# A change to a kernel

A Trainium2 kernel in Tile. Each change is traced through the code before it is run; then its result is given, and at the end why.

## The inputs

From the reference program:

~~~python
D_MODEL = 1024
BATCH = 1
SEQ = 1024
DEPTH = 1
DEC_BATCH = 1
DEC_SEQ = 64
PAST_LEN = 2048
CHUNK = 64
GDN_HEADS = 4
GDN_DK = 128
GDN_DV = 128
GDN_CONV = 4
GDN_QKV = GDN_HEADS * (2 * GDN_DK + GDN_DV)
GDN_BLOCK = CHUNK
MLP_HEADS = 4
MLP_HEAD_DIM = 64
MLP_WIDTH = MLP_HEADS * MLP_HEAD_DIM
MLP_CHUNK = 128
SWA_HEADS = 4
SWA_KV_HEADS = 2
SWA_GROUP = SWA_HEADS // SWA_KV_HEADS
SWA_HEAD_DIM = 64
WINDOW = 128
SWA_BACK = WINDOW // CHUNK
SWA_SCALE = SWA_HEAD_DIM ** -0.5
MIX_WIDTH = GDN_HEADS * GDN_DV + MLP_WIDTH + SWA_HEADS * SWA_HEAD_DIM
D_FF = -(-8 * D_MODEL // (3 * 256)) * 256
IN_SIZES = (GDN_QKV, GDN_HEADS * GDN_DV, GDN_HEADS, GDN_HEADS, MLP_WIDTH, MLP_WIDTH,
            SWA_HEADS * SWA_HEAD_DIM, SWA_KV_HEADS * SWA_HEAD_DIM, SWA_KV_HEADS * SWA_HEAD_DIM)
IN_COLS = sum(IN_SIZES)
EPS = 1e-6
kernel_name = 'hybrid_gdn_gmlp_swa_stream_step'
_first_inputs = setup_inputs
_narrow_inputs = setup_inputs
~~~

The reference program's inputs, by name, type and shape:

~~~text
x_prompt: float32 [1, 1024, 1024]
x_sample: float32 [1, 64, 1024]
cache_swa_k: float32 [1, 1, 128, 2, 64]
cache_swa_v: float32 [1, 1, 128, 2, 64]
state_gdn: float32 [1, 1, 4, 128, 128]
state_gdn_conv: float32 [1, 1, 3, 1536]
norm1_g: float32 [1, 1024]
w_in: float32 [1, 1024, 3080]
gdn_conv_w: float32 [1, 4, 1536]
gdn_a_log: float32 [1, 4]
gdn_dt_bias: float32 [1, 4]
gdn_norm_g: float32 [1, 128]
mlp_ln_g: float32 [1, 4, 64]
mlp_ln_b: float32 [1, 4, 64]
mlp_ws: float32 [1, 4, 128, 128]
mlp_bs: float32 [1, 4, 128]
swa_q_norm_g: float32 [1, 64]
swa_k_norm_g: float32 [1, 64]
swa_sinks: float32 [1, 4]
w_out: float32 [1, 1024, 1024]
norm2_g: float32 [1, 1024]
ffn_w_gate: float32 [1, 1024, 2816]
ffn_w_up: float32 [1, 1024, 2816]
ffn_w_down: float32 [1, 2816, 1024]
~~~

## The kernel

This version passes the check below. Parts that the changes do not touch are left out, as marked.

~~~python
from contextlib import ExitStack
import concourse.bass as bass
import concourse.tile as tile
from concourse import mybir
from concourse._compat import with_exitstack
F32 = mybir.dt.float32
F32R = mybir.dt.float32r
BF16 = mybir.dt.bfloat16
U32 = mybir.dt.uint32
AF = mybir.ActivationFunctionType
ALU = mybir.AluOpType
AX = mybir.AxisListType
PSUM = bass.MemoryType.PSUM
EPS = 1e-6
SEGS = ((0, 384, 0), (384, 384, 0), (768, 256, 64))
NQKV, NIN, DM, DFF = 1536, 3080, 1024, 2816
GELU_A = 0.044715
GELU_B = 0.7978845608028654
C_ID, C_INCL, C_GT, C_LE, C_ONE, C_IP, C_NEG, C_MSK = 0, 128, 192, 320, 448, 576, 640, 704
C_HP = C_MSK + 6 * 64
C_TOT = C_HP + 2
def constants():
# ... lines 23 to 29 left out
    c[:, C_ID:C_ID + 128] = p == q
    c[:, C_INCL:C_INCL + 64] = r <= i
    c[:, C_GT:C_GT + 128] = same & (p > q)
    c[:, C_LE:C_LE + 128] = same & (p <= q)
    c[:, C_ONE:C_ONE + 128] = 1.0
    c[:, C_IP:C_IP + 64] = r == i
    c[:, C_NEG:C_NEG + 64] = np.where(r > i, -30000.0, 0.0)
    for n in range(6):
# ... lines 38 to 40 left out
    c[:, C_HP:C_HP + 2] = (p // 64) == np.arange(2)[None, :]
    return c
@with_exitstack
def hybrid_step(ctx, tc, x_prompt, x_sample, cache_k, cache_v, st_gdn, st_conv, norm1_g, w_in, conv_w, a_log,
# ... lines 45 to 47 left out
    V, A, G, T, SP = nc.vector, nc.scalar, nc.gpsimd, nc.tensor, nc.sync
    pass
    ctx.enter_context(nc.allow_non_contiguous_dma(reason="small parameter vectors"))
    def pool(name, side, bufs=1, **k):
        st = ExitStack()
        p = st.enter_context(tc.tile_pool(name=name, bufs=bufs, side=side, reuse_waits="tile", **k))
        return p, st
    cp, _cp = pool("const", "left")
    wp, _wp = pool("wts", "left")
    op2, _op2 = pool("outs2", "left")
    op1, _op1 = pool("outs1", "left")
    gp, _gp = pool("gdn", "left")
    pp = ctx.enter_context(tc.tile_pool(name="ps", bufs=1, space=PSUM))
    xp, _xp = pool("xt", "right")
    mp, _mp = pool("mix", "right")
    def sb(p, shape, tag, dt=F32, bufs=None):
        return p.tile(shape, dt, tag=tag, name=tag, bufs=bufs)
    def ax():
        return pp.tile([128, 512], F32, tag="ax", name="ax", bufs=6)
    def mmb():
        return pp.tile([128, 512], F32, tag="mm", name="mm", bufs=2)
    def acopy(out, in_, scale=1.0):
        return A.activation(out=out, in_=in_, func=AF.Copy, scale=scale)
    def stt(out, in0, s, in1, op0, op1):
        return V.scalar_tensor_tensor(out=out, in0=in0, scalar=s, in1=in1, op0=op0, op1=op1)
    def tt(out, in0, in1, op):
        return V.tensor_tensor(out=out, in0=in0, in1=in1, op=op)
    def mm(out, lhsT, rhs, start=True, stop=True):
        return T.matmul(out, lhsT, rhs, start=start, stop=stop)
    def bc(ap, shape):
        return ap.to_broadcast(shape)
    class Weights:
        def __init__(self):
            self.src, self.free, self.raw, self.got = [], [], {}, {}
            self.nd = self.ns = 0
        def slots(self, p, n, tag):
            self.free += [(p, f"{tag}{i}") for i in range(n)]
        def add(self, a, b, parts):
            self.src.append((a, b, parts))
            return len(self.src) - 1
        def load(self):
            i = self.nd
            a, b, parts = self.src[i]
            r = sb(wp, [128, 1056], "wr", bufs=3)
            v = r[:, :a * b].rearrange("p (a b) -> p a b", a=a)
            for lo, hi, k0, k1, c0, c1, s in parts:
                SP.dma_start(out=v[lo:hi, k0:k1, c0:c1], in_=s)
            self.raw[i] = r
            self.nd += 1
        def split(self):
# ... lines 98 to 105 left out
            acopy(h[:, :n], r[:, :n])
            tt(l[:, :n], r[:, :n], h[:, :n].bitcast(F32), ALU.subtract)
            self.got[i] = ((p, t), h[:, :n].rearrange("p (a b) -> p a b", a=a),
                           l[:, :n].rearrange("p (a b) -> p a b", a=a))
            self.ns += 1
        def loads(self):
            while self.nd < min(self.ns + 3, len(self.src)):
                self.load()
        def pump(self, n=1):
            while n and self.free and self.ns < len(self.src):
                self.split()
                n -= 1
                self.loads()
        def get(self, i):
            while self.ns <= i:
                self.split()
                self.loads()
            return self.got[i][1:]
        def done(self, i):
            self.free.append(self.got.pop(i)[0])
    W = Weights()
# ... lines 127 to 129 left out
    for s in range(3):
# ... lines 131 to 133 left out
        def tmp_(c):
            return [W.add(4, 256, [(0, 128, 0, 4, 0, 256, wi[:, 4 * h:4 * h + 4, c:c + 256])]) for h in range(2)]
        def fmp_(c):
            return W.add(8, 128, [(0, 128, 0, 8, 0, 128, wi[:, :, c:c + 128])])
        d["sq"] = tmp_(2568)
        for g in range(2):
            d["p%d" % g] = [(kind, hp, fmp_(kind * 512 + (2 * g + hp) * 128)) for kind in range(3) for hp in range(2)]
        d["u"] = [fmp_(2056 + 128 * j) for j in range(2)]
        d["vm"] = tmp_(2312)
# ... lines 143 to 160 left out
    for b in range(11):
        gu = []
        for f in (2 * b, 2 * b + 1):
            gu.append(tuple(W.add(8, 128, [(0, 128, 0, 8, 0, 128, src[:, :, 128 * f:128 * f + 128])])
                            for src in (wg_, wu_)))
        dn = [W.add(1, 1024, [(0, 128, 0, 1, 0, 1024, w_down[0, 128 * f:128 * f + 128, :].unsqueeze(1))])
              for f in (2 * b, 2 * b + 1)]
        ff_plan.append((gu, dn))
    def x_rows(s, t):
        t0, np_, ns = SEGS[s]
        return (x_prompt[0, t0 + 128 * t:t0 + 128 * t + 128, :], 128) if 128 * t < np_ else (x_sample[0], 64)
    xs_tiles = {}
    def x_load(s, t):
        src, r = x_rows(s, t)
        x = sb(xp, [128, DM], "xs", bufs=2)
        G.dma_start(out=x[:r], in_=src)
        xs_tiles[s, t] = x
    x_load(0, 0)
    x_load(0, 1)
    W.load()
    cst = sb(cp, [128, C_TOT], "cst")
    SP.dma_start(out=cst, in_=cst_in)
    prm = sb(cp, [128, 128], "prm")
    SP.dma_start(out=prm[0:8], in_=norm1_g[0].rearrange("(k p) -> k p", p=128))
# ... lines 185 to 189 left out
    W.load()
    ident = cst[:, C_ID:C_ID + 128]
    ones = cst[:, C_ONE:C_ONE + 128]
    alog = sb(cp, [128, 4], "alog")
    A.dma_start(out=alog, in_=a_log[0].partition_broadcast(128))
    dtb = sb(cp, [128, 4], "dtb")
    A.dma_start(out=dtb, in_=dt_bias[0].partition_broadcast(128))
    snk = sb(cp, [128, 4], "snk")
    A.dma_start(out=snk, in_=sinks[0].partition_broadcast(128))
    gkB = sb(cp, [128, 64], "gkB")
    A.dma_start(out=gkB, in_=k_g[0].partition_broadcast(128))
    gqB = sb(cp, [128, 64], "gqB")
    A.dma_start(out=gqB, in_=q_g[0].partition_broadcast(128))
# ... lines 203 to 209 left out
    def gpow(out, in_, a, b, e):
        n = in_.shape[-1]
        r = in_.shape[0]
        G.tensor_scalar(out=out, in0=in_, scalar1=a, scalar2=b, op0=ALU.mult, op1=ALU.add)
        G.tensor_tensor(out=out, in0=out, in1=e[:r, :n], op=ALU.pow)
    def x_stat(x, r):
        jk = sb(wp, [128, DM], "xt2", BF16, bufs=2)
        ss = sb(cp, [128, 1], "ss", bufs=4)
        A.activation(out=jk[:r], in_=x[:r], func=AF.Square, accum_out=ss[:r])
        gpow(ss[:r], ss[:r], 1.0 / DM, EPS, mhalf)
        return ss
    def x_scale(out, x, ss, r):
        acopy(out[:r], x[:r], scale=ss[:r])
    def x_transpose(x, r):
        b = [ax(), ax()]
        for k in range(8):
            T.transpose(b[k // 4][:, (k % 4) * r:(k % 4) * r + r], x[:r, k * 128:k * 128 + 128], ident[:r, :r])
        return b
    def x_evac(b, r, gT, xh, xl, c0):
        for j in range(2):
            t = sb(wp, [128, 4, 128], "xt2", bufs=2)
            src = b[j][:, :4 * r].rearrange("p (k t) -> p k t", k=4)
            tt(t[:, :, :r], src, bc(gT[:, 4 * j:4 * j + 4].unsqueeze(2), [128, 4, r]), ALU.mult)
            h = xh[:, 4 * j:4 * j + 4, c0:c0 + r]
            acopy(h, t[:, :, :r])
            tt(xl[:, 4 * j:4 * j + 4, c0:c0 + r], t[:, :, :r], h.bitcast(F32), ALU.subtract)
    st0 = x_stat(xs_tiles[0, 0], 128)
    x_scale(xs_tiles[0, 0], xs_tiles[0, 0], st0, 128)
    W.pump(1)
    st1 = x_stat(xs_tiles[0, 1], 128)
    pb = ax()
    T.transpose(pb[:, :101], prm[:101, :], ident[:101, :101])
    prmT = sb(cp, [128, 101], "prmT")
    V.tensor_copy(out=prmT, in_=pb[:, :101])
    g1T, g2T = prmT[:, 0:8], prmT[:, 8:16]
    cw = sb(cp, [128, 48], "cw")
    V.tensor_scalar(out=cw, in0=prmT[:, 17:65], scalar1=0.5, scalar2=None, op0=ALU.mult)
    ngh = sb(cp, [128, 1], "ngh")
    V.tensor_scalar(out=ngh, in0=prmT[:, 16:17], scalar1=0.5, scalar2=None, op0=ALU.mult)
    stT = prmT[:, 65:101].rearrange("p (t f) -> p f t", f=12)
    idb = sb(cp, [128, 128], "idb", BF16)
    V.tensor_copy(out=idb, in_=ident)
    neg = sb(cp, [128, 64], "neg", BF16)
    V.tensor_copy(out=neg, in_=cst[:, C_NEG:C_NEG + 64])
    nea = sb(cp, [128, 4], "nea")
    A.activation(out=nea, in_=alog, func=AF.Exp)
    V.tensor_scalar(out=nea, in0=nea, scalar1=-1.0, scalar2=None, op0=ALU.mult)
    sinkc = sb(cp, [128, 2], "sinkc")
    for gi in range(2):
        V.tensor_copy(out=sinkc[64 * gi:64 * gi + 64], in_=snk[64 * gi:64 * gi + 64, gi::2])
# ... lines 260 to 263 left out
    def late_params():
        w4 = sb(mp, [128, 4, 128], "P", bufs=1)
        A.dma_start(out=w4, in_=ws[0].rearrange("h i j -> i h j"))
        for h in range(4):
            A.dma_start(out=bsB[64 * (h % 2):64 * (h % 2) + 64, h // 2, :], in_=bs[0, h].partition_broadcast(64))
        A.dma_start(out=lngB, in_=ln_g[0].rearrange("h d -> (h d)").partition_broadcast(128))
        A.dma_start(out=lnbB, in_=ln_b[0].rearrange("h d -> (h d)").partition_broadcast(128))
        yield
        yield
        yield
        b = ax()
        for h in range(4):
            T.transpose(b[:, 128 * h:128 * h + 128], w4[:, h, :], ident)
        yield
        acopy(wsT.rearrange("p h i -> p (h i)"), b)
        G.memset(wsT[64:128, :, 0:64], 0.0)
    O = [sb(op2 if s == 2 else op1, [128, 8, np_ + ns], "O%d" % s) for s, (t0, np_, ns) in enumerate(SEGS)]
    S = [sb(gp, [128, 2, 128], "S%d" % g) for g in range(2)]
# ... lines 282 to 285 left out
    pend = []
    def spawn(prio, banks, gen):
        aux.append([prio, banks, gen, False])
        aux.sort(key=lambda a: a[0])
    seg = [dict() for _ in SEGS]
    def units(s):
        _, np_, ns = SEGS[s]
        return np_ // 64 + ns // 64
    def cols(s, u):
        return 64 * u
    def gdn_scalars(s):
        d = seg[s]
        ba = d["ba"]
        nt = ba.shape[1]
        sh = [128, nt, 4]
        xa, e, m, p2, s1, s2 = [sb(gp, sh, "gs%d" % i) for i in range(6)]
        bg = sb(gp, [128, nt, 2, 4], "bg")
        A.activation(out=e, in_=ba[:, :, 0:4], func=AF.Exp, scale=-1.0)
        tt(xa, ba[:, :, 4:8], bc(dtb.unsqueeze(1), sh), ALU.add)
        V.tensor_scalar(out=e, in0=e, scalar1=1.0, scalar2=None, op0=ALU.add)
        V.reciprocal(out=bg[:, :, 0, :], in_=e)
        stt(m, xa, -1.0, xa, ALU.mult, ALU.max)
        A.activation(out=m, in_=m, func=AF.Exp, scale=-1.0)
        V.tensor_scalar(out=xa, in0=xa, scalar1=0.0, scalar2=None, op0=ALU.max)
        yield
        yield
        V.tensor_scalar(out=s1, in0=m, scalar1=2.0, scalar2=None, op0=ALU.add)
        V.reciprocal(out=s1, in_=s1)
        tt(s1, s1, m, ALU.mult)
        tt(s2, s1, s1, ALU.mult)
        V.tensor_scalar(out=p2, in0=s2, scalar1=1.0 / 17, scalar2=None, op0=ALU.mult)
        for k in range(7, 0, -1):
            stt(p2, p2, 1.0 / (2 * k + 1), s2, ALU.add, ALU.mult)
        stt(p2, p2, 1.0, s1, ALU.add, ALU.mult)
        stt(p2, p2, 2.0, xa, ALU.mult, ALU.add)
        tt(bg[:, :, 1, :], p2, bc(nea.unsqueeze(1), sh), ALU.mult)
        yield
        b = ax()
        sel = b[:, :8 * nt].rearrange("p (h t v g) -> p h t v g", h=2, t=nt, v=2)
        for half in range(2):
            ntt = nt if (half == 0 or not SEGS[s][2]) else nt - 1
            for hp in range(2):
                mm(sel[64 * hp:64 * hp + 64, half, 0:ntt], ident[:, 64 * half:64 * half + 64],
                   bg[:, 0:ntt, :, hp::2])
        yield
        U = units(s)
        bsel = sb(gp, [128, 2, 2, 6], "bsel", bufs=2)
        if U < 2 * nt:
            G.memset(bsel, 0.0)
        for half in range(2):
            ntt = nt if (half == 0 or not SEGS[s][2]) else nt - 1
            for v in range(2):
                o_ = bsel[:, v].rearrange("p g (t h) -> p t g h", h=2)
                V.tensor_copy(out=o_[:, 0:ntt, :, half], in_=sel[:, half, 0:ntt, v, :])
        gs = bsel[:, 1].rearrange("p g u -> p (g u)")
        gm = sb(gp, [128, 2, 12], "gm")
        for hp in range(2):
            V.tensor_scalar(out=gm[:, hp], in0=gs, scalar1=cst[:, C_HP + hp:C_HP + hp + 1], scalar2=None, op0=ALU.mult)
        yield
        b = ax()
        mm(b[:, 0:12], cst[:, C_LE:C_LE + 128], gs)
        mm(b[:, 12:24], cst[:, C_GT:C_GT + 128], gs)
        mm(b[:, 24:48], ones, gm.rearrange("p h c -> p (h c)"))
        yield
        eg = sb(gp, [128, 4, 2, 6], "eg", bufs=2)
        A.activation(out=eg.rearrange("p a g u -> p (a g u)"), in_=b[:, 0:48], func=AF.Exp)
        ne = sb(gp, [128, 2, 6], "ne", bufs=2)
        V.tensor_scalar(out=ne, in0=eg[:, 0], scalar1=-1.0, scalar2=None, op0=ALU.mult)
        d["beta"], d["g"], d["eg"], d["ne"] = bsel[:, 0], bsel[:, 1], eg, ne
        flags.add(("gs", s))
    def conv(s, g, kind, hp, ps):
        _, np_, ns = SEGS[s]
        d = seg[s]
        ft = 4 * kind + 2 * g + hp
        L = np_ + (67 if ns else 0)
        U = units(s)
        if ("KQ", g) not in d:
            d["KQ", g] = sb(gp, [128, 6, 2, 2, 64], "KQ", bufs=2)
            d["ss", g] = sb(gp, [128, 2, 6], "ssb", bufs=2)
        if kind == 2 and ("vT", g) not in d:
            d["vT", g] = sb(gp, [128, 6, 2, 64], "vT")
        raw = sb(gp, [128, 390], "tr", bufs=9)
        acopy(raw[:, 3:3 + np_], ps[:, :np_])
        if ns:
            acopy(raw[:, np_ + 6:np_ + 70], ps[:, np_:np_ + 64])
            V.tensor_copy(out=raw[:, np_ + 3:np_ + 6], in_=stT[:, ft, :])
        V.tensor_copy(out=raw[:, 0:3], in_=tail[:, ft, :])
        G.tensor_copy(out=tail[:, ft, :], in_=raw[:, np_:np_ + 3])
        if ns:
            G.tensor_copy(out=tail6[:, ft, 0, :], in_=raw[:, np_:np_ + 3])
            G.tensor_copy(out=tail6[:, ft, 1, :], in_=raw[:, np_ + 67:np_ + 70])
        acc = sb(gp, [128, 390], "tr", bufs=9)
        acopy(acc[:, :L], raw[:, :L], scale=cw[:, ft:ft + 1])
        for j in range(1, 4):
            stt(acc[:, :L], raw[:, j:j + L], cw[:, 12 * j + ft:12 * j + ft + 1], acc[:, :L], ALU.mult, ALU.add)
        th = sb(gp, [128, 390], "tr", bufs=9)
        A.activation(out=th[:, :L], in_=acc[:, :L], func=AF.Tanh)
        yield
        yield
        parts = [(0, 0, np_ // 64)] + ([(np_ + 3, np_ // 64, 1)] if ns else [])
        for o, u0, n in parts:
            dst = d["KQ", g][:, u0:u0 + n, 1 - kind, hp, :] if kind < 2 else d["vT", g][:, u0:u0 + n, hp, :]
            stt(dst, th[:, o:o + 64 * n].rearrange("p (u i) -> p u i", i=64), 1.0,
                acc[:, o:o + 64 * n].rearrange("p (u i) -> p u i", i=64), ALU.add, ALU.mult)
        if kind == 2:
            if hp == 1:
                spawn(1, 2, prep(s, g))
            return
        sq = sb(gp, [128, 390], "tr", bufs=9)
        src = d["KQ", g][:, 0:U, 1 - kind, hp, :]
        A.activation(out=sq[:, :64 * U].rearrange("p (u i) -> p u i", i=64), in_=src, func=AF.Square)
        yield
        b = ax()
        for u in range(U):
            mm(b[64 * hp:64 * hp + 64, u:u + 1], sq[:, 64 * u:64 * u + 64], ones[:, 0:1])
        yield
        V.tensor_copy(out=d["ss", g][64 * hp:64 * hp + 64, kind, 0:U], in_=b[64 * hp:64 * hp + 64, 0:U])
    def prep(s, g):
        d = seg[s]
        U = units(s)
        N = 64 * U
        while ("gs", s) not in flags:
            yield "idle"
        KQ, vT, ss = d["KQ", g], d["vT", g], d["ss", g]
        eg = d["eg"]
        rk = sb(gp, [128, 6], "rk")
        irk = sb(gp, [128, 6], "irk")
        b2 = sb(gp, [128, 6], "b2", bufs=2)
        nb2 = sb(gp, [128, 6], "nb2")
        e2 = sb(gp, [128, 6], "e2", bufs=2)
        so = sb(gp, [128, 6], "so", bufs=2)
        d["b2", g], d["e2", g], d["so", g] = b2, e2, so
        V.tensor_scalar(out=rk[:, :U], in0=ss[:, 1, :U], scalar1=EPS, scalar2=None, op0=ALU.add)
        G.tensor_tensor(out=irk[:, :U], in0=rk[:, :U], in1=phalf[:, :U], op=ALU.pow)
        V.reciprocal(out=rk[:, :U], in_=rk[:, :U])
        tt(b2[:, :U], rk[:, :U], d["beta"][:, g, :U], ALU.mult)
        V.tensor_scalar(out=nb2[:, :U], in0=b2[:, :U], scalar1=-1.0, scalar2=None, op0=ALU.mult)
        V.tensor_scalar(out=e2[:, :U], in0=ss[:, 0, :U], scalar1=EPS, scalar2=128.0 * EPS, op0=ALU.add, op1=ALU.mult)
        gt = sb(gp, [128, 390], "tr", bufs=9)
        tt(gt[:, :N].rearrange("p (u i) -> p u i", i=64), bc(d["g"][:, g, :U].unsqueeze(2), [128, U, 64]),
           bc(cst[:, C_INCL:C_INCL + 64].unsqueeze(1), [128, U, 64]), ALU.mult)
        yield
        kb = [ax(), ax()]
        for u in range(U):
            T.transpose(kb[u // 4][:, (u % 4) * 128:(u % 4) * 128 + 128],
                        KQ[:, u, 0].rearrange("p h i -> p (h i)"), ident)
        yield
        kt = sb(gp, [128, 6, 128], "kt", bufs=2)
        for u in range(U):
            acopy(kt[:, u, :], kb[u // 4][:, (u % 4) * 128:(u % 4) * 128 + 128], scale=eg[:, 1, g, u:u + 1])
        yield
        eb = ax()
        mm(eb[:, :N], cst[:, C_GT:C_GT + 128], gt[:, :N], True, False)
        mm(eb[:, :N].rearrange("p (u i) -> p u i", i=64), idb, bc(neg.unsqueeze(1), [128, U, 64]), False, True)
        yield
        D = sb(gp, [128, 390], "tr", bufs=9)
        A.activation(out=D[:, :N], in_=eb[:, :N], func=AF.Exp)
        yield
        vb = [ax(), ax()]
        for u in range(U):
            T.transpose(vb[u // 4][:, (u % 4) * 128:(u % 4) * 128 + 128],
                        vT[:, u].rearrange("p h i -> p (h i)"), ident)
        yield
        vt = sb(gp, [128, 6, 128], "vt", bufs=2)
        for u in range(U):
            acopy(vt[:, u, :], vb[u // 4][:, (u % 4) * 128:(u % 4) * 128 + 128], scale=irk[:, u:u + 1])
        yield
        sc = [ax(), ax()]
        for u in range(U):
            for hp in range(2):
                mm(sc[u // 4][64 * hp:64 * hp + 64, (u % 4) * 128:(u % 4) * 128 + 128].rearrange(
                    "p (k i) -> p k i", k=2), KQ[:, u, 0, hp, :], KQ[:, u, :, hp, :])
        yield
        at = sb(gp, [128, 390], "at", bufs=2)
        Un = sb(gp, [128, 390], "tr", bufs=9)
        for j in range(2):
            n = min(4, U - 4 * j)
            tt(at[:, 256 * j:256 * j + 64 * n].rearrange("p (u i) -> p u i", i=64),
               sc[j][:, :128 * n].rearrange("p (u k i) -> p u k i", k=2, i=64)[:, :, 1, :],
               D[:, 256 * j:256 * j + 64 * n].rearrange("p (u i) -> p u i", i=64), ALU.mult)
        for u in range(U):
            stt(Un[:, 64 * u:64 * u + 64], sc[u // 4][:, (u % 4) * 128:(u % 4) * 128 + 64], nb2[:, u:u + 1],
                D[:, 64 * u:64 * u + 64], ALU.mult, ALU.mult)
        Z = sb(gp, [128, 390], "Z", bufs=2)
        Z3 = Z[:, :N].rearrange("p (u i) -> p u i", i=64)
        def msk(n):
            m = cst[:, C_MSK + 64 * n:C_MSK + 64 * n + 64].bitcast(U32)
            return bc(m.unsqueeze(1), [128, U, 64])
        G.tensor_copy(out=Z3, in_=bc(cst[:, C_IP:C_IP + 64].unsqueeze(1), [128, U, 64]))
        V.copy_predicated(Z3, msk(0), Un[:, :N].rearrange("p (u i) -> p u i", i=64))
        yield
        b = ax()
        for u in range(U):
            for hp in range(2):
                r = slice(64 * hp, 64 * hp + 64)
                mm(b[r, 64 * u:64 * u + 64], Un[r, 64 * u:64 * u + 64], ident[r, r])
        yield
        UT = sb(gp, [128, 390], "tr", bufs=9)
        acopy(UT[:, :N], b[:, :N])
        for n in range(1, 6):
            Zt = sb(gp, [128, 390], "tr", bufs=9)
            V.transpose(out=Zt[:, :N], in_=Z[:, :N])
            yield
            b = ax()
            for u in range(U):
                for hp in range(2):
                    r = slice(64 * hp, 64 * hp + 64)
                    mm(b[r, 64 * u:64 * u + 64], UT[r, 64 * u:64 * u + 64], Z[r, 64 * u:64 * u + 64])
            yield
            Y = sb(gp, [128, 390], "tr", bufs=9)
            acopy(Y[:, :N], b[:, :N])
            yield
            b = ax()
            for u in range(U):
                for hp in range(2):
                    r = slice(64 * hp, 64 * hp + 64)
                    mm(b[r, 64 * u:64 * u + 64], Zt[r, 64 * u:64 * u + 64], Y[r, 64 * u:64 * u + 64])
            yield
            V.copy_predicated(Z3, msk(n), b[:, :N].rearrange("p (u i) -> p u i", i=64))
        d["kt", g], d["vt", g], d["at", g], d["Z", g] = kt, vt, at, Z
        flags.add(("prep", s, g))
    def chain(s, g):
        d = seg[s]
        while ("prep", s, g) not in flags or (s and ("chain", s - 1, g) not in flags):
            yield "idle"
        KQ, kt, vt, at, Z = d["KQ", g], d["kt", g], d["vt", g], d["at", g], d["Z", g]
        eg, ne, b2, so = d["eg"], d["ne"], d["b2", g], d["so", g]
        npu = SEGS[s][1] // 64
        St = S[g]
        for u in range(units(s)):
            if u == npu:
                G.dma_start(out=ns_p[0, 0, 2 * g:2 * g + 2].rearrange("h k v -> k h v"), in_=St)
                St = d["Ss", g]
            yield
            b = ax()
            for kind in range(2):
                for hp in range(2):
                    mm(b[64 * hp:64 * hp + 64, 128 * kind:128 * kind + 128], KQ[:, u, kind, hp, :], St[:, hp, :])
            yield
            w = sb(gp, [128, 128], "w", bufs=2)
            stt(w, b[:, 0:128], ne[:, g, u:u + 1], vt[:, u, :], ALU.mult, ALU.add)
            o1 = sb(gp, [128, 128], "o1", bufs=2)
            acopy(o1, b[:, 128:256], scale=eg[:, 0, g, u:u + 1])
            yield
            b = ax()
            for hp in range(2):
                r = slice(64 * hp, 64 * hp + 64)
                mm(b[r, 0:128], Z[r, 64 * u:64 * u + 64], w[r, :])
            yield
            vn = sb(gp, [128, 128], "vn", bufs=2)
            V.tensor_scalar(out=vn, in0=b[:, 0:128], scalar1=b2[:, u:u + 1], scalar2=None, op0=ALU.mult)
            yield
            bb = [ax(), ax()]
            b = bb[0]
            for hp in range(2):
                r = slice(64 * hp, 64 * hp + 64)
                mm(bb[hp][:, 0:128], kt[r, u, :], vn[r, :])
            for hp in range(2):
                r = slice(64 * hp, 64 * hp + 64)
                mm(b[r, 256:384], at[r, 64 * u:64 * u + 64], vn[r, :])
            yield
            for hp in range(2):
                stt(St[:, hp, :], St[:, hp, :], eg[:, 2 + hp, g, u:u + 1], bb[hp][:, 0:128],
                    ALU.mult, ALU.add)
            tt(vt[:, u, :], b[:, 256:384], o1, ALU.add)
            jo = sb(gp, [128, 128], "jo", bufs=2)
            A.activation(out=jo, in_=vt[:, u, :], func=AF.Square, accum_out=so[:, u:u + 1])
        if SEGS[s][2]:
            G.dma_start(out=ns_s[0, 0, 2 * g:2 * g + 2].rearrange("h k v -> k h v"), in_=St)
        flags.add(("chain", s, g))
        spawn(1, 2, finish(s, g))
        if s < 2:
            spawn(0, 2, chain(s + 1, g))
    def finish(s, g):
        d = seg[s]
        U = units(s)
        vt, so = d["vt", g], d["so", g]
        f = sb(gp, [128, 6], "f", bufs=2)
        stt(f[:, :U], so[:, :U], 1.0 / 128, d["e2", g][:, :U], ALU.mult, ALU.add)
        G.tensor_tensor(out=f[:, :U], in0=f[:, :U], in1=mhalf[:, :U], op=ALU.pow)
        yield
        yield
        while ("z", s) not in flags:
            yield "idle"
        for u in range(U):
            V.tensor_scalar(out=vt[:, u, :], in0=vt[:, u, :], scalar1=f[:, u:u + 1], scalar2=None, op0=ALU.mult)
        yield
        b = [ax(), ax()]
        for u in range(U):
            T.transpose(b[u // 4][:, (u % 4) * 128:(u % 4) * 128 + 128], vt[:, u, :], ident)
        yield
        for j in range(2):
# ... lines 578 to 583 left out
    def conv_out():
        b = [ax(), ax(), ax()]
        for ft in range(12):
            T.transpose(b[ft // 4][0:6, (ft % 4) * 128:(ft % 4) * 128 + 128],
                        tail6[:, ft].rearrange("p a t -> p (a t)"), ident)
        yield
        for j in range(3):
            t = sb(mp, [8, 512], "PT", bufs=1)
            acopy(t[0:6, :], b[j][0:6, :])
            G.dma_start(out=nc_p[0, 0, :, 512 * j:512 * j + 512], in_=t[0:3, :])
            G.dma_start(out=nc_s[0, 0, :, 512 * j:512 * j + 512], in_=t[3:6, :])
    def k_norm(s):
# ... lines 596 to 601 left out
        if s:
            V.tensor_copy(out=kT[:, 0:128], in_=seg[s - 1]["kT"][:, 384:512])
        sq = sb(mp, [128, 6, 64], "sm", bufs=1)
        kf = kr.rearrange("p t (h d) -> p (t h) d", d=64)
        A.activation(out=sq[:, :2 * nt], in_=kf, func=AF.Square)
        ss = sb(mp, [128, 12], "ssk", bufs=2)
        V.tensor_reduce(out=ss[:, :2 * nt], in_=sq[:, :2 * nt], axis=AX.X, op=ALU.add)
        gpow(ss[:, :2 * nt], ss[:, :2 * nt], 1.0 / 64, EPS, mhalf)
        yield
        yield
        tt(kf, kf, bc(ss[:, :2 * nt].unsqueeze(2), [128, 2 * nt, 64]), ALU.mult)
        tt(kf, kf, bc(gkB.unsqueeze(1), [128, 2 * nt, 64]), ALU.mult)
        if ns:
            G.dma_start(out=nk_p[0, 0].rearrange("t h d -> t (h d)"), in_=kr[:, 1, :])
            G.dma_start(out=nk_s[0, 0, 64:128].rearrange("t h d -> t (h d)"), in_=kr[0:64, 2, :])
        yield
        b = ax()
        for t in range(nt):
            if ns and t == nt - 1:
                T.transpose(b[:, 128 * t:128 * t + 64], kr[0:64, t, :], ident[0:64, 0:64])
                T.transpose(b[:, 384:512], d["ck"], ident)
            else:
                T.transpose(b[:, 128 * t:128 * t + 128], kr[:, t, :], ident)
        yield
        acopy(kT[:, 128:128 + np_], b[:, 0:np_])
        if ns:
            acopy(kT[:, 128 + np_:256 + np_], b[:, 384:512])
            acopy(kT[:, 256 + np_:320 + np_], b[:, np_:np_ + 64])
        flags.add(("kT", s))
    def q_norm(s):
        d = seg[s]
        _, np_, ns = SEGS[s]
        qr = d["qraw"]
        nt = qr.shape[1]
        sq = sb(gp, [128, 12, 64], "vT", bufs=1)
        qf = qr.rearrange("p t (h d) -> p (t h) d", d=64)
        A.activation(out=sq[:, :4 * nt], in_=qf, func=AF.Square)
        ss = sb(mp, [128, 12], "ssk", bufs=2)
        V.tensor_reduce(out=ss[:, :4 * nt], in_=sq[:, :4 * nt], axis=AX.X, op=ALU.add)
        gpow(ss[:, :4 * nt], ss[:, :4 * nt], 1.0 / 64, EPS, mhalf)
        yield
        yield
        tt(qf, qf, bc(ss[:, :4 * nt].unsqueeze(2), [128, 4 * nt, 64]), ALU.mult)
        tt(qf, qf, bc(gqB.unsqueeze(1), [128, 4 * nt, 64]), ALU.mult)
        yield
        qT = sb(mp, [128, 6, 2, 64], "qT")
        d["qT"] = qT
        b = [ax(), ax()]
        for gi in range(2):
            for t in range(nt):
                r = 64 if (ns and t == nt - 1) else 128
                T.transpose(b[gi][:, 128 * t:128 * t + r], qr[0:r, t, 128 * gi:128 * gi + 128], ident[0:r, 0:r])
        yield
        n = np_ + ns
        for gi in range(2):
            acopy(qT[:, 0:n // 64, gi, :], b[gi][:, :n].rearrange("p (u i) -> p u i", i=64))
        flags.add(("qT", s))
        spawn(2, 2, swa(s))
    def swa(s):
        d = seg[s]
        t0, np_, ns = SEGS[s]
        while ("kT", s) not in flags or ("qT", s) not in flags:
            yield "idle"
        kT, qT, Vt = d["kT"], d["qT"], d["V"]
        for u in range(units(s)):
            samp = 64 * u >= np_
            n = t0 // 64 + u
            if samp:
                kc, nk, off = 128 + np_, 192, 0
# ... lines 671 to 684 left out
            yield
            sc = [ax()[:, off:off + nk] for kv in range(2)]
            for kv in range(2):
                r = slice(64 * kv, 64 * kv + 64)
# ... lines 689 to 695 left out
            V.tensor_scalar(out=nm, in0=m, scalar1=-1.0, scalar2=None, op0=ALU.mult)
            tt(rd, sinkc, m, ALU.subtract)
            P = sb(mp, [128, 2, 256], "P", bufs=1)
            if off:
                G.memset(P[:, :, 0:off], 0.0)
            for kv in range(2):
                A.activation(out=P[:, kv, off:off + nk], in_=sc[kv], func=AF.Exp, scale=0.125,
                             bias=nm[:, kv:kv + 1], accum_out=rs[:, kv:kv + 1])
            A.activation(out=rd, in_=rd, func=AF.Exp)
            yield
            yield
            tt(rd, rd, rs, ALU.add)
            V.reciprocal(out=rd, in_=rd)
            for kv in range(2):
                V.tensor_scalar(out=P[:, kv, off:off + nk], in0=P[:, kv, off:off + nk], scalar1=rd[:, kv:kv + 1],
                                scalar2=None, op0=ALU.mult)
            yield
            b = ax()
            PTp = b.rearrange("p (j v q) -> p j v q", j=2, v=2)
            for j, (_, r0, cnt) in enumerate(vs):
                for kv in range(2):
                    T.transpose(PTp[0:r0 + cnt, j, kv, :], P[:, kv, 128 * j:128 * j + r0 + cnt], ident)
            yield
            PT = sb(mp, [128, 2, 2, 128], "PT", bufs=1)
# ... lines 720 to 724 left out
            yield
            b = ax()
            for j, (v_, r0, cnt) in enumerate(vs):
                for kv in range(2):
# ... lines 729 to 733 left out
    def u_evac(s, hb, ps, n):
        xu = sb(gp, [128, 390], "tr", bufs=9)
        sq = sb(gp, [128, 390], "tr", bufs=9)
        acopy(xu[:, :n], ps[:, :n])
        A.activation(out=sq[:, :n], in_=xu[:, :n], func=AF.Square)
        yield
        yield
        stt(sq[:, :n], sq[:, :n], 1.0 / GELU_A, xu[:, :n], ALU.add, ALU.mult)
        A.activation(out=sq[:, :n], in_=sq[:, :n], func=AF.Tanh, scale=GELU_A * GELU_B)
        yield
        yield
        stt(O[s][:, 4 + hb, :], sq[:, :n], 1.0, xu[:, :n], ALU.add, ALU.mult)
        flags.add(("u", s, hb))
    def gmlp(s, t, xv, r):
        d = seg[s]
        sq = sb(mp, [128, 256], "vsq", bufs=2)
        A.activation(out=sq[:r], in_=xv[:r], func=AF.Square)
        yield
        yield
        stt(sq[:r], sq[:r], 1.0 / GELU_A, xv[:r], ALU.add, ALU.mult)
        A.activation(out=sq[:r], in_=sq[:r], func=AF.Tanh, scale=GELU_A * GELU_B)
        yield
        yield
        stt(xv[:r], sq[:r], 1.0, xv[:r], ALU.add, ALU.mult)
        bst = sb(mp, [128, 4, 6], "bst")
        mv = sb(mp, [128, 4, 2], "mv", bufs=2)
# ... lines 760 to 762 left out
        for h in range(4):
            V.bn_aggr(out=mv[:r, h, :], in_=bst[:r, h, :])
        G.tensor_scalar(out=rs[:r], in0=mv[:r, :, 1], scalar1=1.0, scalar2=4.0 * EPS, op0=ALU.mult, op1=ALU.add)
        G.tensor_tensor(out=rs[:r], in0=rs[:r], in1=mhalf[:r, :4], op=ALU.pow)
        yield
        yield
        for h in range(4):
            c = slice(64 * h, 64 * h + 64)
            V.tensor_scalar(out=xv[:r, c], in0=xv[:r, c], scalar1=mv[:r, h, 0:1], scalar2=rs[:r, h:h + 1],
                            op0=ALU.subtract, op1=ALU.mult)
        tt(xv[:r], xv[:r], lngB[:r], ALU.mult)
        tt(xv[:r], xv[:r], lnbB[:r], ALU.add)
        if r == 64:
            G.dma_start(out=nm_s[0, 0].rearrange("t h d -> t (h d)"), in_=xv[:64])
        while ("u", s, 0) not in flags or ("u", s, 1) not in flags:
            yield "idle"
        yield
        b = ax()
        for h in range(4):
            p0 = 64 * (h % 2)
# ... lines 783 to 785 left out
        src = b[:, 0:256].rearrange("p (h i) -> p h i", h=2)[:, :, :r]
        tt(tmp[:, :, :r], src, bsB[:, :, :r], ALU.add)
        o_ = O[s][:, 4:6, 128 * t:128 * t + r]
        stt(o_, tmp[:, :, :r], 0.5, o_, ALU.mult, ALU.mult)
        flags.add(("ob", s, t))
    def half_sum(ps, n, p, tag):
        tmp = sb(p, [64, 264], tag + "t")
        acopy(tmp[:, :n], ps[64:128, :n])
        tt(tmp[:, :n], ps[0:64, :n], tmp[:, :n], ALU.add)
        return tmp
    def g0_evac(s, t, ps, samp):
        d = seg[s]
# ... lines 798 to 801 left out
            d["V"] = sb(mp, [128, 3, 128], "V", bufs=2)
# ... lines 803 to 805 left out
        r, src = 128, ps
# ... lines 807 to 810 left out
        V.tensor_copy(out=d["ba"][:r, t, :], in_=src[:r, 256:264])
        if t == nt - 1:
            if samp:
                G.dma_start(out=nv_p[0, 0].rearrange("t h d -> t (h d)"), in_=d["V"][:, 1, :])
                G.dma_start(out=nv_s[0, 0, 64:128].rearrange("t h d -> t (h d)"), in_=d["V"][0:64, 2, :])
            spawn(1, 1, gdn_scalars(s))
            spawn(2, 1, k_norm(s))
    def sq_evac(s, t, ps, samp):
        d = seg[s]
# ... lines 820 to 824 left out
        r, src = 128, ps
# ... lines 826 to 829 left out
        if t == nt - 1:
            spawn(2, 2, q_norm(s))
    def vm_evac(s, t, ps, samp):
        r, src = 128, ps
        if samp:
            r, src = 64, half_sum(ps, 256, mp, "hs")
        xv = sb(mp, [128, 256], "xv", bufs=3)
        acopy(xv[:r], src[:r, 0:256])
        spawn(2, 1, gmlp(s, t, xv, r))
    def z_evac(s, h, ps, n):
        th = sb(gp, [128, 390], "tr", bufs=9)
        A.activation(out=th[:, :n], in_=ps[:, :n], func=AF.Tanh, scale=0.5)
        stt(O[s][:, h, :], th[:, :n], 1.0, ps[:, :n], ALU.add, ALU.mult)
        if h == 3:
            flags.add(("z", s))
    def vstep():
        todo = pend[:]
        del pend[:]
        for f in todo:
            f()
    def run_gen(g):
        try:
            next(g)
            spawn_front.append(g)
        except StopIteration:
            pass
    spawn_front = []
    def fm_group(xh, xl, n, piece, evac):
        h, l = W.get(piece)
        ps = mmb()
# ... lines 860 to 871 left out
        W.done(piece)
        pend.append(lambda: evac(ps))
    def tm_group(xh, xl, c0, samp, pieces, n, evac):
        hl = [W.get(p) for p in pieces]
        ps = mmb()
        for k in range(8):
# ... lines 878 to 882 left out
            else:
                for j, (a, b) in enumerate(((xh, h), (xh, l), (xl, h))):
                    mm(ps[:, :n], a[:, k, c0:c0 + 128], b[:, k % 4, :], k == 0 and j == 0, k == 7 and j == 2)
        pend.append(lambda: evac(ps))
    stats = {(0, 0): st0, (0, 1): st1}
    def x_ahead(s, t):
        x = xs_tiles[s, t]
        r = x_rows(s, t)[1]
        ss = x_stat(x, r)
        yield
        yield
        x_scale(x, x, ss, r)
        flags.add(("xs", s, t))
    def in_proj():
        for s in range(3):
            yield from in_seg(s)
        vstep()
        yield
        yield
    def in_seg(s):
        if 1:
# ... lines 904 to 906 left out
            P = plan[s]
# ... lines 908 to 910 left out
            def xt(t):
                banks[t] = x_transpose(xs_tiles.pop((s, t)), x_rows(s, t)[1])
            def xe(t):
                r = x_rows(s, t)[1]
                x_evac(banks.pop(t), r, g1T, xh, xl, 128 * t)
                if r == 64:
                    acopy(xh[:, :, 320:384], xl[:, :, 256:320].bitcast(F32))
            def more_x(t):
                if t < nt:
                    x_load(s, t)
                    spawn(-1, 0, x_ahead(s, t))
            vstep()
            W.pump()
# ... lines 924 to 928 left out
            for t in range(nt):
# ... lines 930 to 937 left out
                yield
                while t + 1 < nt and ("xs", s, t + 1) not in flags:
                    yield
                    yield
                if t + 1 < nt:
                    xt(t + 1)
                tm_group(xh, xl, 128 * t, ns and t == nt - 1, P["g0"], 264,
                         lambda ps, t=t: g0_evac(s, t, ps, ns and t == nt - 1))
                yield
            for p in P["g0"]:
                W.done(p)
            if s == 0:
                spawn(3, 1, late_params())
            if ns:
                d = seg[s]
# ... lines 953 to 961 left out
            for t in range(nt):
                vstep()
                W.pump()
                yield
                tm_group(xh, xl, 128 * t, ns and t == nt - 1, P["sq"], 256,
                         lambda ps, t=t: sq_evac(s, t, ps, ns and t == nt - 1))
                yield
            for p in P["sq"]:
                W.done(p)
            for g in range(2):
                for kind, hp, piece in P["p%d" % g]:
                    vstep()
                    W.pump()
                    yield
                    yield from fm_group(xh, xl, n, piece, lambda ps, a=(s, g, kind, hp): spawn(-1, 1, conv(*a, ps)))
                    yield
                if s == 0:
                    spawn(0, 2, chain(0, g))
            for hb in range(2):
                vstep()
                W.pump()
                yield
                yield from fm_group(xh, xl, n, P["u"][hb], lambda ps, hb=hb: spawn(-1, 0, u_evac(s, hb, ps, n)))
                yield
            if ns:
                spawn(3, 3, conv_out())
            for t in range(nt):
                vstep()
                W.pump()
                yield
                tm_group(xh, xl, 128 * t, ns and t == nt - 1, P["vm"], 256,
                         lambda ps, t=t: vm_evac(s, t, ps, ns and t == nt - 1))
                yield
# ... lines 995 to 1040 left out
    def drain(keep):
        while not keep():
            yield
            yield
# ... lines 1045 to 1052 left out
        src = x_prompt[0, 128 * t:128 * t + 128, :] if t < 8 else x_sample[0]
# ... lines 1054 to 1071 left out
    def add_y(t, h, ps):
        c = slice(512 * h, 512 * h + 512)
        if t < 8:
            tt(y[t][:, c], ps, y[t][:, c], ALU.add)
        else:
            tmp = sb(wp, [64, 512], "xt2", bufs=2)
            acopy(tmp, ps[64:128, :])
            tt(y[t][:64, c], ps[0:64, :], y[t][:64, c], ALU.add)
            tt(y[t][:64, c], tmp, y[t][:64, c], ALU.add)
# ... lines 1081 to 1116 left out
    def after(t, h, ps):
        add_y(t, h, ps)
        seen[t] = seen.get(t, 0) + 1
        if seen[t] == 2 and t >= 6:
            spawn(0, 2, norm2(t))
# ... lines 1122 to 1125 left out
        ss = x_stat(y[t], r)
# ... lines 1127 to 1155 left out
    def ffn_evac(b, f, c, pg, pu):
        n = sum(SEGS[c][1:])
        sg = sb(hp_, [128, 384], "xn", bufs=2)
        A.activation(out=sg[:, :n], in_=pg[:, :n], func=AF.Silu)
        tt(sg[:, :n], sg[:, :n], pu[:, :n], ALU.mult)
        hh = sb(fp, [128, 384], "hh", F32R, bufs=5)
        hl = sb(fp, [128, 384], "hl", F32R, bufs=5)
        acopy(hh[:, :n], sg[:, :n])
        tt(hl[:, :n], sg[:, :n], hh[:, :n].bitcast(F32), ALU.subtract)
        if c == 2:
            acopy(hh[:, 320:384], hl[:, 256:320].bitcast(F32))
        hts[b, f, c] = (hh, hl)
# ... lines 1168 to 1170 left out
        ps = [mmb(), ax()]
# ... lines 1172 to 1203 left out
                def fin(t=t, h=h, ps=ps):
                    add_y(t, h, ps)
                    if b == 10 and h == 1:
                        dst = y_p[0, 128 * t:128 * t + 128, :] if t < 8 else y_s[0]
                        SP.dma_start(out=dst, in_=y[t][:dst.shape[0]])
# ... lines 1209 to 1238 left out
_INS = ['x_prompt', 'x_sample', 'cache_swa_k', 'cache_swa_v', 'state_gdn', 'state_gdn_conv', 'norm1_g', 'w_in',
        'gdn_conv_w', 'gdn_a_log', 'gdn_dt_bias', 'gdn_norm_g', 'mlp_ln_g', 'mlp_ln_b', 'mlp_ws', 'mlp_bs',
        'swa_q_norm_g', 'swa_k_norm_g', 'swa_sinks', 'w_out', 'norm2_g', 'ffn_w_gate', 'ffn_w_up', 'ffn_w_down']
_OUTS = [(1, 1024, 1024), (1, 64, 1024), (1, 1, 128, 2, 64), (1, 1, 128, 2, 64), (1, 1, 4, 128, 128),
         (1, 1, 3, 1536), (1, 1, 128, 2, 64), (1, 1, 128, 2, 64), (1, 1, 4, 128, 128), (1, 1, 3, 1536),
         (1, 1, 64, 4, 64)]
def kernel(**inputs):
# ... lines 1246 to 1251 left out
    for name in _INS + ['constants']:
        a = _np.ascontiguousarray(constants() if name == 'constants' else inputs[name])
        arrays[f"in_{name}_dram"] = a
        args.append(nc.dram_tensor(f"in_{name}_dram", a.shape, mybir.dt.from_np(a.dtype), kind="ExternalInput").ap())
    for i, shape in enumerate(_OUTS):
        args.append(nc.dram_tensor(f"out_{i}_dram", shape, F32, kind="ExternalOutput").ap())
# ... lines 1258 to 1262 left out
~~~

## The check

Each version is built for the chip and then run in the instruction-level simulator with its race detector on. The run must end, and the outputs must be finite and agree with the reference within bounds. A version can fail by a data race, a semaphore race, a deadlock, NaN or inf, wrong values, a read of memory that it has not written, or a refusal by the build. The simulator fills memory that was never written with NaN and refuses most reads of bytes that still belong to an earlier tile. Tile gives a tile its slot at its first write; tiles of one tag take their slots in the order in which the code first writes them, while other ready work may be reordered; a deadlock over slots is found when the kernel is built.

## Change 1, to the kernel above

~~~diff
--- before.py
+++ after.py
@@ -320,6 +320,8 @@
         stt(p2, p2, 2.0, xa, ALU.mult, ALU.add)
         tt(bg[:, :, 1, :], p2, bc(nea.unsqueeze(1), sh), ALU.mult)
         yield
+        yield
+        yield
         b = ax()
         sel = b[:, :8 * nt].rearrange("p (h t v g) -> p h t v g", h=2, t=nt, v=2)
         for half in range(2):
@@ -361,7 +363,6 @@
         U = units(s)
         if ("KQ", g) not in d:
             d["KQ", g] = sb(gp, [128, 6, 2, 2, 64], "KQ", bufs=2)
-            d["ss", g] = sb(gp, [128, 2, 6], "ssb", bufs=2)
         if kind == 2 and ("vT", g) not in d:
             d["vT", g] = sb(gp, [128, 6, 2, 64], "vT")
         raw = sb(gp, [128, 390], "tr", bufs=9)
@@ -387,27 +388,17 @@
             dst = d["KQ", g][:, u0:u0 + n, 1 - kind, hp, :] if kind < 2 else d["vT", g][:, u0:u0 + n, hp, :]
             stt(dst, th[:, o:o + 64 * n].rearrange("p (u i) -> p u i", i=64), 1.0,
                 acc[:, o:o + 64 * n].rearrange("p (u i) -> p u i", i=64), ALU.add, ALU.mult)
-        if kind == 2:
-            if hp == 1:
-                spawn(1, 2, prep(s, g))
-            return
-        sq = sb(gp, [128, 390], "tr", bufs=9)
-        src = d["KQ", g][:, 0:U, 1 - kind, hp, :]
-        A.activation(out=sq[:, :64 * U].rearrange("p (u i) -> p u i", i=64), in_=src, func=AF.Square)
-        yield
-        b = ax()
-        for u in range(U):
-            mm(b[64 * hp:64 * hp + 64, u:u + 1], sq[:, 64 * u:64 * u + 64], ones[:, 0:1])
-        yield
-        V.tensor_copy(out=d["ss", g][64 * hp:64 * hp + 64, kind, 0:U], in_=b[64 * hp:64 * hp + 64, 0:U])
+        if kind == 2 and hp == 1:
+            spawn(1, 2, prep(s, g))
     def prep(s, g):
         d = seg[s]
         U = units(s)
         N = 64 * U
         while ("gs", s) not in flags:
             yield "idle"
-        KQ, vT, ss = d["KQ", g], d["vT", g], d["ss", g]
+        KQ, vT = d["KQ", g], d["vT", g]
         eg = d["eg"]
+        ss = sb(gp, [128, 2, 6], "ssb")
         rk = sb(gp, [128, 6], "rk")
         irk = sb(gp, [128, 6], "irk")
         b2 = sb(gp, [128, 6], "b2", bufs=2)
@@ -415,24 +406,33 @@
         e2 = sb(gp, [128, 6], "e2", bufs=2)
         so = sb(gp, [128, 6], "so", bufs=2)
         d["b2", g], d["e2", g], d["so", g] = b2, e2, so
+        Z = sb(gp, [128, 390], "Z", bufs=2)
+        Z3 = Z[:, :N].rearrange("p (u i) -> p u i", i=64)
+        G.tensor_copy(out=Z3, in_=bc(cst[:, C_IP:C_IP + 64].unsqueeze(1), [128, U, 64]))
+        gt = sb(gp, [128, 390], "tr", bufs=9)
+        tt(gt[:, :N].rearrange("p (u i) -> p u i", i=64), bc(d["g"][:, g, :U].unsqueeze(2), [128, U, 64]),
+           bc(cst[:, C_INCL:C_INCL + 64].unsqueeze(1), [128, U, 64]), ALU.mult)
+        def token_major(src):
+            b = [ax(), ax()]
+            for u in range(U):
+                T.transpose(b[u // 4][:, (u % 4) * 128:(u % 4) * 128 + 128], src(u).rearrange("p h i -> p (h i)"), ident)
+            return [b[u // 4][:, (u % 4) * 128:(u % 4) * 128 + 128] for u in range(U)]
+        def sums(kind, b):
+            for u in range(U):
+                jk = sb(gp, [128, 128], "jo", BF16, bufs=2)
+                A.activation(out=jk, in_=b[u], func=AF.Square, accum_out=ss[:, kind, u:u + 1])
+        yield
+        kb = token_major(lambda u: KQ[:, u, 0])
+        yield
+        sums(1, kb)
         V.tensor_scalar(out=rk[:, :U], in0=ss[:, 1, :U], scalar1=EPS, scalar2=None, op0=ALU.add)
         G.tensor_tensor(out=irk[:, :U], in0=rk[:, :U], in1=phalf[:, :U], op=ALU.pow)
+        kt = sb(gp, [128, 6, 128], "kt", bufs=2)
+        for u in range(U):
+            acopy(kt[:, u, :], kb[u], scale=eg[:, 1, g, u:u + 1])
         V.reciprocal(out=rk[:, :U], in_=rk[:, :U])
         tt(b2[:, :U], rk[:, :U], d["beta"][:, g, :U], ALU.mult)
         V.tensor_scalar(out=nb2[:, :U], in0=b2[:, :U], scalar1=-1.0, scalar2=None, op0=ALU.mult)
-        V.tensor_scalar(out=e2[:, :U], in0=ss[:, 0, :U], scalar1=EPS, scalar2=128.0 * EPS, op0=ALU.add, op1=ALU.mult)
-        gt = sb(gp, [128, 390], "tr", bufs=9)
-        tt(gt[:, :N].rearrange("p (u i) -> p u i", i=64), bc(d["g"][:, g, :U].unsqueeze(2), [128, U, 64]),
-           bc(cst[:, C_INCL:C_INCL + 64].unsqueeze(1), [128, U, 64]), ALU.mult)
-        yield
-        kb = [ax(), ax()]
-        for u in range(U):
-            T.transpose(kb[u // 4][:, (u % 4) * 128:(u % 4) * 128 + 128],
-                        KQ[:, u, 0].rearrange("p h i -> p (h i)"), ident)
-        yield
-        kt = sb(gp, [128, 6, 128], "kt", bufs=2)
-        for u in range(U):
-            acopy(kt[:, u, :], kb[u // 4][:, (u % 4) * 128:(u % 4) * 128 + 128], scale=eg[:, 1, g, u:u + 1])
         yield
         eb = ax()
         mm(eb[:, :N], cst[:, C_GT:C_GT + 128], gt[:, :N], True, False)
@@ -441,14 +441,11 @@
         D = sb(gp, [128, 390], "tr", bufs=9)
         A.activation(out=D[:, :N], in_=eb[:, :N], func=AF.Exp)
         yield
-        vb = [ax(), ax()]
-        for u in range(U):
-            T.transpose(vb[u // 4][:, (u % 4) * 128:(u % 4) * 128 + 128],
-                        vT[:, u].rearrange("p h i -> p (h i)"), ident)
+        vb = token_major(lambda u: vT[:, u])
         yield
         vt = sb(gp, [128, 6, 128], "vt", bufs=2)
         for u in range(U):
-            acopy(vt[:, u, :], vb[u // 4][:, (u % 4) * 128:(u % 4) * 128 + 128], scale=irk[:, u:u + 1])
+            acopy(vt[:, u, :], vb[u], scale=irk[:, u:u + 1])
         yield
         sc = [ax(), ax()]
         for u in range(U):
@@ -466,12 +463,9 @@
         for u in range(U):
             stt(Un[:, 64 * u:64 * u + 64], sc[u // 4][:, (u % 4) * 128:(u % 4) * 128 + 64], nb2[:, u:u + 1],
                 D[:, 64 * u:64 * u + 64], ALU.mult, ALU.mult)
-        Z = sb(gp, [128, 390], "Z", bufs=2)
-        Z3 = Z[:, :N].rearrange("p (u i) -> p u i", i=64)
         def msk(n):
             m = cst[:, C_MSK + 64 * n:C_MSK + 64 * n + 64].bitcast(U32)
             return bc(m.unsqueeze(1), [128, U, 64])
-        G.tensor_copy(out=Z3, in_=bc(cst[:, C_IP:C_IP + 64].unsqueeze(1), [128, U, 64]))
         V.copy_predicated(Z3, msk(0), Un[:, :N].rearrange("p (u i) -> p u i", i=64))
         yield
         b = ax()
@@ -502,6 +496,11 @@
                     mm(b[r, 64 * u:64 * u + 64], Zt[r, 64 * u:64 * u + 64], Y[r, 64 * u:64 * u + 64])
             yield
             V.copy_predicated(Z3, msk(n), b[:, :N].rearrange("p (u i) -> p u i", i=64))
+        yield
+        qb = token_major(lambda u: KQ[:, u, 1])
+        yield
+        sums(0, qb)
+        V.tensor_scalar(out=e2[:, :U], in0=ss[:, 0, :U], scalar1=EPS, scalar2=128.0 * EPS, op0=ALU.add, op1=ALU.mult)
         d["kt", g], d["vt", g], d["at", g], d["Z", g] = kt, vt, at, Z
         flags.add(("prep", s, g))
     def chain(s, g):
@@ -548,7 +547,7 @@
                 stt(St[:, hp, :], St[:, hp, :], eg[:, 2 + hp, g, u:u + 1], bb[hp][:, 0:128],
                     ALU.mult, ALU.add)
             tt(vt[:, u, :], b[:, 256:384], o1, ALU.add)
-            jo = sb(gp, [128, 128], "jo", bufs=2)
+            jo = sb(gp, [128, 128], "jo", BF16, bufs=2)
             A.activation(out=jo, in_=vt[:, u, :], func=AF.Square, accum_out=so[:, u:u + 1])
         if SEGS[s][2]:
             G.dma_start(out=ns_s[0, 0, 2 * g:2 * g + 2].rearrange("h k v -> k h v"), in_=St)
@@ -643,6 +642,8 @@
         yield
         tt(qf, qf, bc(ss[:, :4 * nt].unsqueeze(2), [128, 4 * nt, 64]), ALU.mult)
         tt(qf, qf, bc(gqB.unsqueeze(1), [128, 4 * nt, 64]), ALU.mult)
+        yield
+        yield
         yield
         qT = sb(mp, [128, 6, 2, 64], "qT")
         d["qT"] = qT
~~~

### Trace

**1. The diff, hunk by hunk.**
- `gdn_scalars`: two more `yield`s before the `sel` matmuls.
- `conv`: the `ssb` allocation goes, as do the Square into a `tr` tile, the ones-matmuls into an `ax` bank and the copy into `ss`. `prep` is still spawned at kind 2, hp 1.
- `prep`, head: `ss` is now `sb(gp, [128, 2, 6], "ssb")`, one slot instead of two. `Z` and its identity copy, and `gt`, move up.
- `prep`, body: `token_major` takes two `ax` banks, and `sums` writes BF16 `jo` tiles (two slots) plus `ss[:, kind, u:u+1]`. `kb` feeds both `sums(1)` and `kt`.
- `prep`, tail: Q is transposed, `sums(0, qb)` runs, and `e2` is written.
- `chain`: `jo` becomes BF16.
- `q_norm`: two more `yield`s.

**2. Do the new sums land in the same cells?** In `conv`, kind 0 (Q) is stored at index 1 and kind 1 (K) at index 0, by `1 - kind`. `KQ[:, u, 0]` is [128 dk, 2, 64]. Its transpose puts token `64*hp + i` on partitions and dk on the 128 free elements, so `accum_out` sums dk. That is the old cell `ss[64*hp + i, kind, u]`. `sums(1, kb)` is K and `sums(0, qb)` is Q. The values match.

**3. Trips over u.** Segments 0 and 1 have U = 6: u = 0..3 use bank 0 at columns 0..511, and u = 4, 5 use bank 1 at 0..255. Segment 2 has U = 256/64 + 1 = 5, and conv's parts `(0, 0, 4)` and `(259, 4, 1)` fill u = 0..4. Readers use `:U`. No unwritten cell is read.

**4. Operand legality.** ScalarE reads PSUM, and its `jo` output is BF16 in SBUF, so the 4-byte rule that the Trainium skill gives for PSUM writes does not apply. The accumulator is F32 `ss`; `x_stat` already pairs a BF16 output with an F32 `accum_out` on the same instruction. Nothing reads `jo`. GpSimd touches only SBUF (`Z`, `irk`).

**5. Moved reads.** `rk` is written from `ss[:, 1]` after `sums(1)`. GpSimd reads it into `irk`, then `V.reciprocal` overwrites it; Tile tracks that write-after-read. `irk` precedes `vt`, and `nb2` precedes `Un`. `e2` is written before the `prep` flag, and `finish` reads it only after `chain`. The removed conv sums took only their own waits with them.

**6. Does the earlier Z write hold the slots differently?** `Z` has two slots, and a third Z waits for an earlier chain to end. The first PSUM tile that depends on Z is still the one in the n = 1 loop. `kt`, also two slots and freed by the chain, was already written before that point. The move adds no new wait on that ring.

**7. How long does one `ss` live?** Its first write is the u = 0 activation in `sums(1, kb)`, after two yields of the working part. Its last read is `V.tensor_scalar(out=e2[:, :U], in0=ss[:, 0, :U], ...)`. Yields before `sums(0)`: ten up to the UT step, 5 × 4 = 20 in the inversion loop, and two around `qb`, 32 in all. The only `ssb` slot is thus held through almost all of `prep`. The old tile had `bufs=2`, one per g.

**8. What if `prep(s, 1)` reaches `sums(1)` before `prep(s, 0)` reaches `sums(0)`?** The code order would then be:
- `prep(s,0)`: `sums(1)`, which takes `ssb` and jo tiles;
- `prep(s,1)`: `sums(1)`, whose activation writes a new jo and a new `ssb`;
- `prep(s,0)`: `sums(0)`, whose activations write further jo tiles, then `e2`.

The second group's activation needs the `ssb` slot, which is released only after the first prep's `e2`. That `e2` needs the first prep's `sums(0)`, whose jo tiles come later in the `jo` tag's order than the blocked one. First writes of one tag keep code order, so neither can go first. That is a cycle over `ssb` and `jo`, found at build. Reordering other ready work does not break it.

**9. Can the two preps overlap in that way?** They are spawned six feature-major groups apart, each after its own `conv` at kind 2, hp 1, with equal lag. Overlap of this kind occurs if six groups take fewer than about 30 steps of the first prep. Each group has one yield before `fm_group`, one after, and those inside it. The generators alternate matmul and vector phases, and the visible stages keep even counts. With two yields inside, six groups give 24 steps, short of 30; with four inside they give 36. The body of `fm_group` and the scheduler `advance`/`drive` are left out, so the count is not settled. Both preps have priority 1 and two banks, so 2 + 2 plus a chain's 2 fits six `ax` slots; nothing printed forbids running them together.

**10. Does anything printed serialise the preps?** `prep` waits only on `("gs", s)`, with no flag on the other g. `kt`, `vt`, `at`, `Z`, `b2`, `e2` and `so` all have two slots, as overlap or chain lifetime needs. `rk`, `irk` and `nb2` have one, but they are dead by `Un`, about nine yields in. `vT` has one slot, free after the `vb` transposes. Only `ssb` now combines one slot with a lifetime to the end.

**11. Chain's `jo` against prep's.** A chain's jo tiles interleave with prep's. Without overlap of two preps, each blocked jo depends on `kb` or `qb` and earlier code, so no cycle forms from that sharing alone.

**12. Weighing.** Values, addresses and operands hold up. The one serious place is the single `ssb` slot held from `sums(1)` to `e2`, crossed with the ordered `jo` tag. If the two heads-pair preps of a segment overlap, which the printed lines allow and the step counts make plausible, the build finds a deadlock. If the unseen pacing keeps them apart, the version passes. The forecast leans to deadlock, with real doubt because the pacing lines are not shown.

Verdict before the run: it deadlocks (chance of passing: 42 in 100).

### Result

The version deadlocked.

~~~text
DeadlockException: Deadlock detected!
Tile Z_3222 (needed by I-3223, InstTensorCopy from kernel.py::411) is waiting for a slot of tag 'Z' (without tag= or offset=, a tile's tag is its name) of pool 'gdn' (bufs=2); all of that tag's slots are held by Z_1468, Z_905.
Tile xs_2261 (needed by I-2262, InstDMACopy from kernel.py::176) is waiting for a slot of tag 'xs' (without tag= or offset=, a tile's tag is its name) of pool 'xt' (bufs=2); all of that tag's slots are held by xs_2011, xs_2013.
Tile ssb_1461 (needed by I-1521, InstActivation from kernel.py::423) is waiting for a slot of tag 'ssb' (without tag= or offset=, a tile's tag is its name) of pool 'gdn' (bufs=1); all of that tag's slots are held by ssb_898.
Tile ax_1689 (needed by I-1691, InstMatmult from kernel.py::76) is waiting for a slot of tag 'ax' (without tag= or offset=, a tile's tag is its name) of pool 'ps' (bufs=6); all of that tag's slots are held by ax_1502, ax_1503, ax_1634, ax_1635, ax_1681, ax_1682.
Tile hw1_2114 (needed by I-2116, InstActivation from kernel.py::70) is waiting for a slot of tag 'hw1' (without tag= or offset=, a tile's tag is its name) of pool 'wts' (bufs=1); all of that tag's slots are held by hw1_1832.
Tile mm_2036 (needed by I-2037, InstMatmult from kernel.py::76) is waiting for a slot of tag 'mm' (without tag= or offset=, a tile's tag is its name) of pool 'ps' (bufs=2); all of that tag's slots are held by mm_1801, mm_1923.
Tile hw2_2213 (needed by I-2215, InstActivation from kernel.py::70) is waiting for a slot of tag 'hw2' (without tag= or offset=, a tile's tag is its name) of pool 'wts' (bufs=1); all of that tag's slots are held by hw2_1901.
Tile wr_2118 (needed by I-2119, InstDMACopy from kernel.py::94) is waiting for a slot of tag 'wr' (without tag= or offset=, a tile's tag is its name) of pool 'wts' (bufs=3); all of that tag's slots are held by wr_1836, wr_1905, wr_2009.
[cut]
~~~

## Trying a fix

Steps 7 and 8 found it. `ssb_1461`, the second pair's sums tile at I-1521, needs the sole slot held by `ssb_898` until the first `prep` writes `e2`; that write needs later `jo` tiles. Dropping `bufs=2` set it off. A second slot lets both preps overlap.

~~~diff
--- before.py
+++ after.py
@@ -399,5 +399,5 @@
         KQ, vT = d["KQ", g], d["vT", g]
         eg = d["eg"]
-        ss = sb(gp, [128, 2, 6], "ssb")
+        ss = sb(gp, [128, 2, 6], "ssb", bufs=2)
         rk = sb(gp, [128, 6], "rk")
         irk = sb(gp, [128, 6], "irk")
~~~

The second pair's first Square can take its own `ssb` slot, so the ordered `jo` tiles reach the first pair's `e2`. The original also had two `ssb` slots, so space should fit. The remaining risk is `Z_3222`: it waits for an earlier chain, and the longer `prep` may move that chain past the next segment's first write of `Z` or `KQ`. Passing seems likely. Chance of passing: 82 in 100.

The patched version passed the check.

The pass confirms that a second `ssb` slot ends the deadlock, and the patch cures the fault for the check; it was not run on a chip. It gives up one small slot of space, no overlap and no other part of the change. The message is cut and its printed part shows no `jo` wait, so that leg stays likely, and the forecast's worry about `Z` and `KQ` did not come true. No other printed place needs the mend.

## Why change 1 failed

The rule: first writes of one tag keep code order, as the check's text says, and a slot frees only after its tile's last use. A tag whose tile lives almost through `prep` therefore needs one slot for each `prep` that can be open, if the last use that would free a slot can itself be held up behind the blocked first write.

Before the change `ssb` had `bufs=2`. `conv` allocated the tile at the group's first piece and filled it with copies from an `ax` bank, so `e2` needed no `jo` tile.

On a chip. The build stops while the instructions are being ordered, so no program exists and nothing reaches a chip.

On a chip. The build stops while the instructions are being ordered, so no program exists and nothing reaches a chip.

The trace in hindsight. Steps 7 and 8 decided it, and the patched version bears out that the single `ssb` slot was needed for the deadlock.

Step 7's 32 yields recount correctly from the first working yield: 2 + 8, then 5 × 4, then 2; 30 of them follow the first `ssb` write.

Step 9 rested on the unseen `fm_group` and `advance`/`drive`, and left the overlap open. The message settles it: the second prep's sums were waiting while the first still held the slot. The held Z tiles alone would not show this, since a chain also keeps its Z after its prep ends. Step 8's `jo` leg stays likely. All six `ax` slots are printed as held, but the message does not show whether that is a leg of the cycle. The trace named no second fault, and the run of the patched version showed none.

To carry over. When a change moves the first write or last read of a tile into a generator that runs for two head pairs at once, count that tag's slots against the lifetimes that can overlap. Then look for another ordered tag, such as `jo` or `ax` here, that the blocked write shares with the step meant to free the slot.
